# A change to a kernel

A Trainium2 kernel in raw Bass for eight cores. Each change is traced through the code before it is run; then its result is given, and at the end why.

## The inputs

From the reference program:

~~~python
D_MODEL = 1024
BATCH = 4
SEQ = 8192
DEPTH = 1
CHUNK = 64
MIX_WIDTH = D_MODEL
CONV_WIDTH = D_MODEL // 2
CONV_HEADS = 8
CONV_K = 31
GMLP_WIDTH = D_MODEL // 2
GMLP_HEADS = 8
GMLP_HEAD_DIM = GMLP_WIDTH // GMLP_HEADS
GMLP_CHUNK = 2 * CHUNK
IN_WIDTH = 2 * CONV_WIDTH + 2 * GMLP_WIDTH
D_FF = 2816
FFN_CONV_K = 3
NORM_EPS = 1e-6
LN_EPS = 1e-5
kernel_name = "hybrid_conformer_gmlp_convffn_block"
def setup_inputs(seed: int = 0) -> dict:
    key = jax.random.key(seed)
    ks = jax.random.split(key, 24)
    f32 = jnp.float32
    nrm = lambda k, s, scale: jax.random.normal(k, s, f32) * scale
    L = DEPTH
    return {
        "x": jax.random.normal(ks[0], (BATCH, SEQ, D_MODEL), f32),
        "mix_norm_g": 1.0 + nrm(ks[1], (L, D_MODEL), 0.02),
        "w_in": nrm(ks[2], (L, D_MODEL, IN_WIDTH), D_MODEL ** -0.5),
        "b_in": nrm(ks[3], (L, IN_WIDTH), 0.02),
        "conv_a_w": nrm(ks[4], (L, CONV_K, CONV_WIDTH), CONV_K ** -0.5),
        "conv_a_b": nrm(ks[5], (L, CONV_WIDTH), 0.02),
        "ln_a_g": 1.0 + nrm(ks[6], (L, CONV_WIDTH), 0.02),
        "ln_a_b": nrm(ks[7], (L, CONV_WIDTH), 0.02),
        "ln_b_g": 1.0 + nrm(ks[8], (L, GMLP_WIDTH), 0.02),
        "ln_b_b": nrm(ks[9], (L, GMLP_WIDTH), 0.02),
        "w_spatial": nrm(ks[10], (L, GMLP_HEADS, GMLP_CHUNK, GMLP_CHUNK), GMLP_CHUNK ** -0.5),
        "b_spatial": 1.0 + nrm(ks[11], (L, GMLP_HEADS, GMLP_CHUNK), 0.02),
        "w_out": nrm(ks[12], (L, MIX_WIDTH, D_MODEL), MIX_WIDTH ** -0.5),
        "ffn_norm_g": 1.0 + nrm(ks[13], (L, D_MODEL), 0.02),
        "w_up": nrm(ks[14], (L, D_MODEL, 2 * D_FF), D_MODEL ** -0.5),
        "conv_f_w": nrm(ks[15], (L, FFN_CONV_K, 2 * D_FF), FFN_CONV_K ** -0.5),
        "conv_f_b": nrm(ks[16], (L, 2 * D_FF), 0.02),
        "w_down": nrm(ks[17], (L, D_FF, D_MODEL), D_FF ** -0.5),
        "final_norm_g": 1.0 + nrm(ks[18], (D_MODEL,), 0.02),
    }
~~~

## The kernel

This version passes the check below. Parts that the changes do not touch are left out, as marked.

~~~python
import numpy as np
from contextlib import ExitStack
import concourse.bass as bass
import concourse.mybir as mybir
from concourse.bass_utils import run_bass_kernel_spmd
F32 = mybir.dt.float32
BF16 = mybir.dt.bfloat16
AF = mybir.ActivationFunctionType
ALU = mybir.AluOpType
NCORES = 8
D = 1024
SEQ = 8192
TOK = 4096
HALO = 128
TT = 512
NT = TOK // TT
DFF = 2816
NFC = DFF // 128
KD = D // 128
RMS_EPS = 1e-6
LN_EPS = 1e-5
NSLOT = 4
NSET = 3
SLOT_EL = 4096
NUNIT = 23
C_G1, C_G2, C_G3 = 0, 8, 16
C_BIN = 24
C_CB = 36
C_LAG = 40
C_LAB = 44
C_CFW = 48
C_CFB = 180
C_HM = 224
# ... lines 34 to 39 left out
EDGES = ((0, 8), (8, 16), (16, 22))
IN_COLS = {0: 512, 1: 0, 2: 1024, 3: 1536}
DN_GROUPS = ((0, 8), (8, 8), (16, 6))
G_COL = {"g1": C_G1, "g2": C_G2, "g3": C_G3}
K_MASK, K_TAPS, K_IDENT, K_TAPSF, NK = 0, 128, 256, 288, 412
def tile_len(ti):
    return HALO if ti == 0 else TT
def tile_col(ti):
# ... lines 48 to 57 stand in the diff
    return 1 - ti if ti < 2 else ti
def norm_order(which, ti):
    return [("sq", which, ti), ("stat", which, ti), ("y", which, ti, 0), ("y", which, ti, 1)]
# ... lines 61 to 77 stand in the diff
    for ti in range(1, NT + 1):
        between = {}
        def put(slot, *stages):
# ... lines 81 to 91 stand in the diff
            put(1, n3[1], n3[2])
            put(2, n3[3])
            for i in range(4):
                put(3 + i, ("store", ti - 1, (2 * i, 2 * i + 1)))
            if far <= NT:
                for i, stage in enumerate(load_x(far)):
                    put(7 + i, stage)
# ... lines 99 to 101 left out
        if nxt <= NT:
# ... lines 103 to 109 left out
            n2 = norm_order("g2", nxt)
            if far <= NT:
                n1 = norm_order("g1", far)
# ... lines 113 to 123 left out
        for slot, stage in enumerate(units):
# ... lines 125 to 132 left out
def unit_of(stage):
    if stage[0] in ("in", "out"):
        return stage[2]
    if stage[0] == "invv":
        return 3
    if stage[0] == "up":
        return 6 + stage[2]
    if stage[0] == "dn":
        return 17 + stage[2] * 3 + stage[3]
    return None
def bank_plan(order):
    count = [0] * 8
    plan = {}
    idle = list(range(8))
    def take(label, hold=False):
        b = idle.pop(0)
        if not hold:
            idle.append(b)
        count[b] += 1
        plan[label] = (b, count[b])
    def release(label):
        idle.append(plan[label][0])
    for stage in order:
        kind = stage[0]
# ... lines 157 to 172 left out
        elif kind == "st2":
            take(("mean", stage[1]), hold=True)
            take(("msq", stage[1]), hold=True)
        elif kind == "lna":
            release(("mean", stage[1]))
            release(("msq", stage[1]))
        elif kind == "out":
            for e in range(4):
                take(("out", stage[1], (stage[2] - 4) * 4 + e))
        elif kind == "up":
# ... lines 183 to 190 stand in the diff
                for i in range(4):
                    take(("dn", ti, sw * 4 + i), hold=True)
            if gi == 2:
                for i in range(4):
                    release(("dn", ti, sw * 4 + i))
    return plan
def last_group(stage):
    if stage[0] == "in":
        return stage + (3,)
    if stage[0] == "invv":
        return stage + (tile_len(stage[1]) // 128 - 1,)
# ... lines 202 to 208 stand in the diff
    dt = nc.dram_tensor
    xs_d = dt("xs", [128, KD * (HALO + TOK)], F32, kind="ExternalInput").ap()
    w_all = dt("w_all", [NUNIT, 128, SLOT_EL], F32, kind="ExternalInput").ap()
    vecs_d = dt("vecs", [128, NV], F32, kind="ExternalInput").ap()
    tiles_d = dt("tiles", [128, 512], F32, kind="ExternalInput").ap()
    cvt_d = dt("cvt", [128, 4, 512], F32, kind="ExternalInput").ap()
    small_d = dt("small", [128, NK], F32, kind="ExternalInput").ap()
    outT = dt("outT", [D, TOK], F32, kind="ExternalOutput").ap()
    scr = dt("scr", [NUNIT, 128, SLOT_EL + 64], BF16, kind="Internal").ap()
    outT_v = outT.rearrange("(k p) t -> p k t", p=128)
# ... lines 219 to 237 stand in the diff
        if casts:
            cast_total[slot] += 16
            fills.append(("cast", cast_total[slot]))
        else:
            load_total[slot] += 16
            fills.append(("load", load_total[slot]))
        if keeps[n]:
            keep_total[slot] += 16
# ... lines 246 to 248 left out
    with ExitStack() as es:
        sem = lambda name: es.enter_context(nc.semaphore(name))
# ... lines 251 to 253 left out
        w_cast = [sem(f"w_cast{i}") for i in range(NSLOT)]
        w_full = [sem(f"w_full{i}") for i in range(NSLOT)]
        w_kept = [sem(f"w_kept{i}") for i in range(NSLOT)]
        o_done = [sem(f"o_done{k}") for k in range(KD)]
        full = [sem(f"ps_full{b}") for b in range(8)]
        free = [sem(f"ps_free{b}") for b in range(8)]
        p_zero = sem("p_zero")
        d_zero = sem("d_zero")
        d_const = sem("d_const")
        d_wsm = sem("d_wsm")
        d_lbb = sem("d_lbb")
# ... lines 265 to 270 stand in the diff
        a_gv = sem("a_gv")
        d_bn = sem("d_bn")
        a_rsb = sem("a_rsb")
        d_vln = sem("d_vln")
        d_sgu = sem("d_sgu")
        d_cev = sem("d_cev")
# ... lines 277 to 289 left out
        sb = lambda name, shape, dtp: es.enter_context(nc.sbuf_tensor(name, shape, dtp))
        ring = [sb(f"ring{i}", [128, SLOT_EL], BF16) for i in range(NSLOT)]
# ... lines 292 to 294 left out
        mx = sb("mx", [128, KD, TT], BF16)
        a = sb("a", [128, 4 * (31 + TT)], BF16)
        a_i = a[:].rearrange("p (t c) -> p t c", c=4)
        a_p = a[:].rearrange("p (c t) -> p c t", c=4)
        ash = sb("ash", [128, 16 * (TT + 28)], BF16)
        ash_i = ash[:].rearrange("p (j t c) -> p j t c", j=4, c=4)
        ash_p = ash[:].rearrange("p (j c t) -> p j c t", j=4, c=4)
        cu = sb("cu", [128, 4, TT], F32)
        vt = sb("vt", [128, 4, 512], F32)
        vln = sb("vln", [128, 4, 512], BF16)
# ... lines 305 to 311 left out
        acc = [[sb(f"acc{i}{j}", [128, TT], F32) for j in range(2)] for i in range(NSET)]
        hist = sb("hist", [128, NFC, 2, 2 + 4 * NT], F32)
        bbuf = [sb(f"bb{i}", [128, TT], F32) for i in range(2)]
        ed = [sb(f"ed{i}", [128, NFC, 2, 2], F32) for i in range(2)]
        bsp = sb("bsp", [128, 4, 128], F32)
        yh = sb("yh", [128, KD, 2], BF16)
        yc_h = sb("yc_h", [128, KD, 2], BF16)
        diag = sb("diag", [128, 128, 32], BF16)
        small = acc[0][0]
# ... lines 321 to 324 left out
        wsm = sb("wsm", [128, 8, 128], BF16)
        tiles = sb("tiles_s", [128, 512], F32)
        vecs = sb("vecs_s", [128, NV], F32)
        onesm = sb("onesm", [128, 128], BF16)
# ... lines 329 to 331 left out
        rsb = sb("rsb", [128, 4], F32)
        psb = [es.enter_context(nc.psum_tensor(f"ps{i}", [128, 512], F32)) for i in range(8)]
        xh = xbuf[0][:, 0:2, :].rearrange("p a (k t) -> p (a k) t", t=HALO)
        sq2 = g[:, 0:8, :]
        y1_h = g[:, 8:10, :].rearrange("p a (k t) -> p (a k) t", t=HALO)
        mx_h = g[:, 10:12, :].rearrange("p a (k t) -> p (a k) t", t=HALO)
# ... lines 338 to 344 stand in the diff
        hc_t = acc[2][1][:, 128:376].rearrange("p (i c t) -> p i c t", i=2, c=4)
# ... lines 346 to 352 stand in the diff
        block = es.enter_context(nc.Block())
        vcol = lambda c: vecs[:, c:c + 1]
        bank = lambda label: psb[plan[label][0]]
        full_of = lambda label: (full[plan[label][0]], plan[label][1])
# ... lines 357 to 363 stand in the diff
        vt_no = lambda ti: {1: 0, 0: 4}[ti] if ti < 2 else 5 + (ti - 2) * 4
        def x_of(which, ti, k):
            if ti == 0:
                return xh[:, k, HALO - norm_len(which, ti):HALO]
            return xbuf[ti % NX][:, k, :]
        def sq_of(which, ti, k):
            if ti == 0:
                return mx_h[:, k, :] if which == "g1" else y1_h[:, k, 0:2]
            return sq2[:, k, :] if (which, ti) == ("g1", 2) else mx[:, k, :]
        rstd_of = lambda which, ti: st_r_h[:, 0:norm_len(which, ti)] if ti == 0 else st_r[:]
        y1_of = lambda ti: y1_h if ti == 0 else y1
        cu_of = lambda ti: cu_h if ti == 0 else cu
        vt_of = lambda ti: vt_h if ti == 0 else vt
        vln_of = lambda ti: vln_h if ti == 0 else vln
# ... lines 378 to 383 left out
        def unit_read(n):
            s = uses[n]
            if s[0] != "dn":
                return full_of(last_group(s))
            if s[3] == 2:
                return full_of(("dn", s[1], s[2] * 4 + 3))
            return (dn_read, 4 * (s[1] - 1) + 2 * s[2] + s[3] + 1)
        dn_read = sem("dn_read")
        @block.tensor
        def _(pe):
            def group(label, pairs, out, ready=()):
                b, n = plan[label]
                if n > 1:
                    pe.wait_ge(free[b], n - 1)
                for i, (lhsT, rhs) in enumerate(pairs):
                    if i < len(ready):
                        pe.wait_ge(*ready[i])
                    mm = pe.matmul(out, lhsT, rhs, start=(i == 0), stop=(i == len(pairs) - 1))
                mm.then_inc(full[b], 1)
            for stage in order:
                kind = stage[0]
# ... lines 405 to 411 stand in the diff
                    b, use = plan[stage]
                    if use > 1:
                        pe.wait_ge(free[b], use - 1)
                    for ch in range(4):
                        for hh in range(2):
                            for i in range(2):
                                mm = pe.matmul(psb[b][64 * hh:64 * hh + 64, ch * 128:(ch + 1) * 128],
                                               lbb[i][:, ch * 128 + hh * 64:ch * 128 + hh * 64 + 64],
                                               wsm[:, 2 * ch + hh, :], start=i == 0, stop=i == 1)
                    mm.then_inc(full[b], 1)
                elif kind == "stat":
                    _, which, ti = stage
                    T = norm_len(which, ti)
                    m = norm_no[which, ti]
                    if m == 0:
                        pe.wait_ge(d_const, 2)
                    group(stage, [(onesm[:], sq_of(which, ti, k)) for k in range(KD)], bank(stage)[:, 0:T],
# ... lines 429 to 440 stand in the diff
                    for s in range(tile_len(ti) // 128):
                        group(stage + (s,), [(y1_of(ti)[:, k, s * 128:(s + 1) * 128], w[:, k, :]) for k in range(KD)], bank(stage + (s,))[:, :])
                elif kind == "sp":
                    _, ti, ch = stage
                    nsub = tile_len(ti) // 128
                    pe.wait_ge(d_vln, vt_no(ti) + nsub)
# ... lines 447 to 464 stand in the diff
                    taken = lambda j, c0: ash_i[:, j, c0:c0 + T, ch] if interleaved(ti) else ash_p[:, j, ch, c0:c0 + T]
                    for q in range(8):
                        for j in range(4):
                            mm = pe.matmul(psb[b][32 * j:32 * j + 32, 0:T], diag[:, (4 * ch + j) * 8 + q, :],
                                           taken(j, 4 * q), start=q == 0, stop=q == 7, tile_position=(0, 32 * j))
                    mm.then_inc(full[b], 1)
                elif kind == "st2":
                    ti = stage[1]
                    T = late_len(ti)
                    sums = [("mean", ti), ("msq", ti)]
                    for ch in range(4):
# ... lines 476 to 479 left out
                        for i, label in enumerate(sums):
                            b, use = plan[label]
                            if ch == 0 and use > 1:
                                pe.wait_ge(free[b], use - 1)
                            mm = pe.matmul(psb[b][:, 0:T], ones5[:], yc_of(ti)[:, 4 * i + ch, :], start=ch == 0, stop=ch == 3)
                            if ch == 3:
                                mm.then_inc(full[b], 1)
                elif kind == "out":
                    _, ti, u = stage
                    T = late_len(ti)
# ... lines 490 to 495 left out
                elif kind == "up":
                    _, ti, j = stage
                    w = slot_w(n)
                    for pr in range(2):
                        jj = 2 * j + pr
                        wg = lambda k: w[:, k, 2 * pr * 128:(2 * pr + 1) * 128]
                        wv = lambda k: w[:, k, (2 * pr + 1) * 128:(2 * pr + 2) * 128]
# ... lines 503 to 522 stand in the diff
                    for i in range(4):
                        b, use = plan[("dn", ti, sw * 4 + i)]
                        if gi == 0 and use > 1:
                            pe.wait_ge(free[b], use - 1)
                        for c in range(cnt):
                            mm = pe.matmul(psb[b][:, :], rv[:, c, i * 128:(i + 1) * 128], g[:, f0 + c, :],
                                           start=f0 + c == 0, stop=f0 + c == NFC - 1)
                        if gi == 2 and i < 3:
                            mm.then_inc(full[b], 1)
                    if gi < 2:
                        mm.then_inc(dn_read, 1)
                    else:
                        mm.then_inc(full[b], 1)
        @block.scalar
        def _(act):
            def gate_tail(ti, jj):
# ... lines 539 to 544 stand in the diff
                    _, which, ti = stage
                    m = norm_no[which, ti]
                    if m > 0:
                        before = [x for x in norm_no if norm_no[x] == m - 1][0]
                        act.wait_ge(*full_of(("stat",) + before))
                    if which == "g1":
                        if ti > 2:
                            act.wait_ge(*full_of(("out", ti - 1, 7)))
# ... lines 553 to 562 left out
                elif kind == "y" and stage[3] == 0:
                    _, which, ti, _ = stage
                    T = norm_len(which, ti)
# ... lines 566 to 570 left out
                    elif ti > 0:
                        act.wait_ge(d_y, m * KD)
                    act.wait_ge(*full_of(label))
                    act.activation(out=rstd, in_=bank(label)[:, 0:T], func=AF.Ln, bias=vcol(C_EPSR),
                                   scale=1.0).then_inc(rsem(label), 1)
                    act.wait_ge(*free_of(label))
# ... lines 577 to 592 stand in the diff
                    for s in range(tile_len(ti) // 128):
                        act.wait_ge(*free_of(stage + (s,)))
                        act.activation(out=vt_of(ti)[:, s, :], in_=vt_of(ti)[:, s, :], func=AF.Gelu).then_inc(a_gv, 1)
                elif kind == "vln":
                    ti = stage[1]
                    nsub = tile_len(ti) // 128
                    act.wait_ge(d_bn, 2 * (vt_no(ti) + nsub))
                    _, var, rs = bn_of(ti)
                    if ti > 1:
                        act.wait_ge(d_vln, vt_no(ti))
                    act.activation(out=rs[:, 0:nsub], in_=var[:, 0:nsub, 1], func=AF.Ln, bias=vcol(C_EPSL),
                                   scale=1.0).then_inc(a_rsb, 1)
                    act.wait_ge(a_rsb, 2 * turn(ti) + 1)
                    act.activation(out=rs[:, 0:nsub], in_=rs[:, 0:nsub], func=AF.Exp, scale=-0.5).then_inc(a_rsb, 1)
                elif kind == "conv":
                    _, ti, ch = stage
                    T = tile_len(ti)
# ... lines 610 to 617 stand in the diff
                    act.activation(out=yc_of(ti)[:, 4 + ch, :], in_=src, func=AF.Square, bias=vcol(C_CB + ch),
                                   scale=1.0).then_inc(rsem(stage), 1)
                elif kind == "lna":
                    ti = stage[1]
                    _, var, rs = ln_of(ti)
                    act.wait_ge(*free_of(("msq", ti)))
# ... lines 624 to 627 left out
                    act.activation(out=rs, in_=rs, func=AF.Exp, scale=-0.5).then_inc(a_ra, 1)
                    for ch in range(4):
                        act.wait_ge(d_lna, 8 * turn(ti) + 2 * ch + 2)
                        act.activation(out=mix_of(ti, ch), in_=cc_of(ti, ch), func=AF.Silu, bias=vcol(C_LAB + ch),
                                       scale=vcol(C_LAG + ch)).then_inc(a_silu, 1)
                elif kind == "up":
                    _, ti, j = stage
                    for jj in (2 * j, 2 * j + 1):
# ... lines 636 to 645 stand in the diff
                        if no >= NSET:
                            act.wait_ge(p_g, no - NSET + 1)
                        act.activation(out=ag[:, 2:TT], in_=bank(gate)[:, 2:TT], func=AF.Identity,
                                       bias=vcol(C_CFB + jj), scale=vcol(C_CFW + 88 + jj))
                        act.activation(out=bbuf[jj % 2][:, 2:TT], in_=bank(gate)[:, 1:TT - 1], func=AF.Identity, bias=0.0,
                                       scale=vcol(C_CFW + 44 + jj)).then_inc(a_up, 1)
                        act.wait_ge(*full_of(val))
                        act.activation(out=av[:, 2:TT], in_=bank(val)[:, 2:TT], func=AF.Identity,
                                       bias=vcol(C_CFB + NFC + jj), scale=vcol(C_CFW + 88 + NFC + jj)).then_inc(a_up, 1)
                        if jj > 0:
# ... lines 656 to 661 stand in the diff
                    act.wait_ge(p_edge, 18 * (ti - 1) + 6 * grp + 6)
                    act.activation(out=ed[1][:, f0:f1, 0, :], in_=ed[0][:, f0:f1, 0, :], func=AF.Silu).then_inc(a_edge, 1)
        @block.vector
        def _(dve):
            dve.memset(onesm[:], 1.0 / D).then_inc(d_const, 1)
            dve.memset(ones5[:], 1.0 / 512).then_inc(d_const, 1)
            for stage in order:
# ... lines 669 to 683 left out
                elif kind == "y":
# ... lines 685 to 687 left out
                    for k in range(4 * half, 4 * half + 4):
                        src = x_of(which, ti, k)
                        if which == "g3":
                            dst = src
                            dve.wait_ge(*free_of(("dn", ti, k)))
                        elif which == "g1":
                            dst = y1_of(ti)[:, k, :]
                        else:
                            dst = yh[:, k, :] if ti == 0 else y[:, k, :]
                            dve.wait_ge(*free_of(("out", ti, k)))
                        dve.scalar_tensor_tensor(out=dst, in0=src, scalar=vcol(G_COL[which] + k), in1=rstd_of(which, ti),
                                                 op0=ALU.mult, op1=ALU.mult).then_inc(d_y, 1)
# ... lines 700 to 713 stand in the diff
                    sums, var, _ = bn_of(ti)
                    if ti == 1:
                        dve.wait_ge(*free_of(("bsp",)))
                    nsub = tile_len(ti) // 128
                    for s in range(nsub + 1):
                        if s < nsub:
                            label = stage + (s,)
                            dve.wait_ge(*full_of(label))
# ... lines 722 to 728 left out
                elif kind == "vln":
# ... lines 730 to 732 left out
                    for s in range(tile_len(ti) // 128):
                        dve.tensor_scalar(out=vln_of(ti)[:, s, :], in0=vt_of(ti)[:, s, :], scalar1=var[:, s, 0:1], scalar2=rs[:, s:s + 1],
                                          op0=ALU.subtract, op1=ALU.mult).then_inc(d_vln, 1)
                elif kind == "sp":
# ... lines 737 to 742 stand in the diff
                    if ch == 0:
# ... lines 744 to 757 stand in the diff
                        dve.wait_ge(*free_of(("in", 0, 1, e)))
                    dve.tensor_scalar(out=a_i[:, 0:30, :], in0=a_h[:, HALO - 30:HALO, :], scalar1=vcol(C_HM),
# ... lines 760 to 766 stand in the diff
                        dve.memset(a_p[:, 0:3, 30 + TT], 0.0).then_inc(d_zero, 1)
                    dve.tensor_copy(out=new, in_=old).then_inc(d_cev, 1)
                elif kind == "hconv":
                    for i in range(2):
                        dve.tensor_tensor(out=hc_t[:, i, :, :], in0=a_h[:, HALO - 32 + i:HALO - 1 + i, :].rearrange("p t c -> p c t"),
                                          in1=taps_f, op=ALU.mult).then_inc(d_hconv, 1)
                    dve.wait_ge(d_hconv, 2)
                    dve.tensor_reduce(out=hc_s, in_=hc_t, op=ALU.add, axis=mybir.AxisListType.X).then_inc(d_hconv, 1)
# ... lines 775 to 780 left out
                elif kind == "lna":
                    ti = stage[1]
                    T = late_len(ti)
# ... lines 784 to 829 left out
                elif kind == "dn" and stage[3] == 2:
                    _, ti, sw, _ = stage
                    for dc in range(sw * 4, sw * 4 + 4):
# ... lines 833 to 836 left out
                        dve.tensor_tensor(out=dst, in0=dst, in1=bank(label)[:, :], op=ALU.add).then_inc(rsem(label), 1)
        @block.gpsimd
        def _(pool):
            def gate_mul(ti, jj):
                ag, av = acc[set_of(ti, jj)]
                pool.wait_ge(a_gate, up_no(ti, jj) + 1)
                pool.wait_ge(*free_of(("val", ti, jj)))
                if jj == 0 and ti > 1:
# ... lines 845 to 867 stand in the diff
                        ag = acc[set_of(ti, jj)][0]
                        pool.wait_ge(*free_of(("gate", ti, jj)))
                        pool.tensor_tensor(out=ag[:, 2:TT], in0=ag[:, 2:TT], in1=bbuf[jj % 2][:, 2:TT], op=ALU.add).then_inc(p_add, 1)
                        if jj > 0:
# ... lines 872 to 874 left out
                elif kind == "edge":
                    _, ti, grp = stage
                    f0, f1 = EDGES[grp]
                    h0 = 4 * (ti - 1)
                    e0 = 18 * (ti - 1) + 6 * grp
                    spread = lambda c: (vecs[:, c:c + 44].rearrange("p (v j) -> p j v", v=2)[:, f0:f1, :]
                                        .unsqueeze(3).to_broadcast([128, f1 - f0, 2, 2]))
                    raw = lambda tap: hist[:, f0:f1, :, h0 + tap:h0 + tap + 2]
# ... lines 883 to 889 stand in the diff
                            pool.wait_ge(p_edge, e0 + 3)
                        pool.tensor_tensor(out=e_term, in0=raw(tap), in1=spread(C_CFW + 44 * tap), op=ALU.mult).then_inc(p_edge, 1)
                        pool.wait_ge(p_edge, e0 + 2 * tap)
                        pool.tensor_tensor(out=e_sum, in0=e_sum, in1=e_term, op=ALU.add).then_inc(p_edge, 1)
                    pool.wait_ge(p_edge, e0 + 5)
                    pool.tensor_tensor(out=e_sum, in0=e_sum, in1=spread(C_CFB), op=ALU.add).then_inc(p_edge, 1)
                elif kind == "edgemul":
                    _, ti, grp = stage
                    f0, f1 = EDGES[grp]
                    no = 3 * (ti - 1) + grp + 1
                    pool.wait_ge(p_edge, 6 * no)
                    pool.wait_ge(a_edge, no)
                    pool.tensor_tensor(out=g[:, f0:f1, 0:2], in0=ed[1][:, f0:f1, 0, :], in1=ed[0][:, f0:f1, 1, :],
                                      op=ALU.mult).then_inc(p_edgemul, 1)
        @block.sync
# ... lines 905 to 928 stand in the diff
                    loaded += 1
                if kind == "keep":
                    for n in range(NSLOT):
                        keep(n)
                if kind == "shift":
                    ti = stage[1]
                    T = tile_len(ti)
                    sp.wait_ge(d_cev, ti)
                    if ti == 1:
                        sp.wait_ge(p_zero, 1)
                    else:
                        sp.wait_ge(*full_of(("conv", ti - 1, 3)))
                    if interleaved(ti - 1) and not interleaved(ti):
                        sp.wait_ge(d_zero, 1)
                    for e in range(4):
# ... lines 944 to 949 stand in the diff
                                dst, src = ash_p[32 * r:32 * r + 32, j, :, :], a_p[32 * j:32 * j + 32, :, r:r + T + 28]
                            sp.dma_start(out=dst, in_=src).then_inc(s_shift, 16)
                elif kind == "lx":
                    _, ti, part = stage
                    T = tile_len(ti)
                    k = 2 * part
# ... lines 956 to 961 stand in the diff
                        sp.wait_ge(o_done[k], 16 * (ti - NX))
                        sp.wait_ge(o_done[k + 1], 16 * (ti - NX))
                    kn = 2 if ti else KD
# ... lines 965 to 971 stand in the diff
                    _, ti, ks = stage
                    oc = (ti - 1) * TT
                    for k in ks:
                        sp.wait_ge(d_y, norm_no["g3", ti] * KD + k + 1)
                        sp.dma_start(out=outT_v[:, k, oc:oc + TT], in_=xbuf[ti % NX][:, k, :]).then_inc(o_done[k], 16)
            for k in range(KD):
                sp.wait_ge(o_done[k], 16 * NT)
# ... lines 979 to 982 left out
    for u, c0 in IN_COLS.items():
# ... lines 984 to 1023 left out
    small = np.empty((128, NK), np.float32)
# ... lines 1025 to 1032 left out
        t0 = half * TOK
# ... lines 1034 to 1055 left out
~~~

## The check

Each version is built for the chip and then run in the instruction-level simulator with its race detector on. The run must end, and the outputs must be finite and agree with the reference within bounds. A version can fail by a data race, a semaphore race, a deadlock, NaN or inf, wrong values, a read of memory that it has not written, or a refusal by the build. The simulator fills memory that was never written with NaN and refuses most reads of bytes that still belong to an earlier tile. The race detector takes semaphore waits and drains, with what follows from them, as order. Queue order serves between TensorE's matmuls and transposes, except in the row-tile case below; on another engine it does not order a compute instruction's write after an earlier compute instruction's read, whatever the distance. It also counts as data races, when nothing orders them, two engines on one PSUM bank and 32-partition quadrant, reads included; two matmuls from different row tiles of one tiling mode into one bank and quadrant; and two Pool instructions in which different Q7 cores both read or both write the same 16 partitions, the cores being counted from each operand's start partition. A wait on an engine's compute instruction covers its earlier compute instructions. Most reads of SBUF or PSUM bytes last written under another tensor's name are refused, padding included.

## Change 1, to the kernel above

~~~diff
--- before.py
+++ after.py
@@ -48,10 +48,12 @@
     return 0 if ti == 0 else HALO + (ti - 1) * TT
 def late_len(ti):
     return 2 if ti == 0 else TT
+def first_col(ti, u):
+    return 0 if ti else (HALO - 32 if u < 2 else HALO - 2)
 def norm_len(which, ti):
     return late_len(ti) if which == "g2" else tile_len(ti)
 def kept_late(u):
-    return u >= 17 or (u >= 6 and u % 2 == 1)
+    return u >= 17 or u in (4, 5) or (u >= 6 and u % 2 == 1)
 def interleaved(ti):
     return ti <= 2
 def turn(ti):
@@ -61,17 +63,17 @@
 def load_x(ti):
     return [("lx", ti, part) for part in range(4 if ti else 1)]
 def start_order():
-    order = load_x(1) + load_x(0)
     n1, n0, n2 = norm_order("g1", 1), norm_order("g1", 0), norm_order("g1", 2)
-    order += [n1[0], n1[1], n1[2], n1[3], n0[0], n0[1], n0[2], n0[3]]
-    order += [("in", 1, 0), ("in", 0, 0), ("in", 0, 1), ("cev", 0), ("in", 1, 1)]
-    order += load_x(2) + [("shift", 1), ("keep",), ("wsm",), ("diag",)]
-    order += [("in", 1, 2), ("in", 0, 2), ("bsp",), ("invv", 1), ("invv", 0), ("vln", 1), ("vln", 0), n2[0]]
-    order += [("sp", 1, ch) for ch in range(4)] + [("hconv",)] + [("sp", 0, ch) for ch in range(4)] + [n2[1], n2[2], n2[3], ("cev", 1)]
-    order += [("conv", 1, ch) for ch in range(4)] + [("st2", 1), ("st2", 0), ("lna", 1), ("lna", 0), ("in", 2, 0)]
+    order = load_x(1) + load_x(0) + n1 + [n0[0], ("in", 1, 0)] + n0[1:]
+    order += [("in", 1, 1), ("in", 0, 0), ("in", 0, 1), ("cev", 0), ("shift", 1)]
+    order += load_x(2) + [("keep",), ("wsm",), ("diag",)]
+    order += [("in", 1, 2), ("in", 0, 2), ("bsp",), ("invv", 1), ("invv", 0), ("vln", 1), ("vln", 0), ("hconv",), ("cev", 1)]
+    order += [n2[0]] + [("conv", 1, ch) for ch in range(3)] + [n2[1]] + [("sp", 1, ch) for ch in range(4)]
+    order += [n2[2], n2[3], ("conv", 1, 3), ("st2", 1), ("lna", 1), ("in", 2, 0)]
+    order += [("sp", 0, ch) for ch in range(4)] + [("st2", 0), ("lna", 0), ("in", 2, 1), ("shift", 2)]
     order += [("out", 1, 4), ("out", 0, 4), ("out", 1, 5), ("out", 0, 5)]
     m1, m0 = norm_order("g2", 1), norm_order("g2", 0)
-    order += [m1[0], m0[0], ("in", 2, 1), m1[1], m0[1], m1[2], m1[3], m0[2], m0[3], ("in", 2, 2), ("shift", 2)]
+    order += [m1[0], m0[0], ("in", 2, 2), m1[1], m0[1], m1[2], m1[3], m0[2], m0[3], ("invv", 2)]
     return order
 def stage_order():
     order = start_order()
@@ -81,11 +83,10 @@
             between.setdefault(slot, []).extend(stages)
         nxt, far = ti + 1, ti + 2
         if ti == 1:
-            put(0, ("invv", 2))
             put(1, ("vln", 2))
             put(2, ("cev", 2))
             for i, stage in enumerate(load_x(3)):
-                put(i, stage)
+                put(8 + i, stage)
         else:
             n3 = norm_order("g3", ti - 1)
             put(0, n3[0])
@@ -183,8 +184,8 @@
             for jj in (2 * stage[2], 2 * stage[2] + 1):
                 take(("gate", stage[1], jj))
                 take(("val", stage[1], jj))
-                if stage[1] == 1:
-                    take(("yh", jj))
+            if stage[1] == 1:
+                take(("yh", stage[2]))
         elif kind == "dn":
             _, ti, sw, gi = stage
             if gi == 0:
@@ -202,7 +203,7 @@
     if stage[0] == "out":
         return ("out", stage[1], (stage[2] - 4) * 4 + 3)
     if stage[0] == "up":
-        return ("yh", 2 * stage[2] + 1) if stage[1] == 1 else ("val", stage[1], 2 * stage[2] + 1)
+        return ("yh", stage[2]) if stage[1] == 1 else ("val", stage[1], 2 * stage[2] + 1)
     return None
 def build_nc():
     nc = bass.Bass("TRN2", target_bir_lowering=False)
@@ -219,19 +220,30 @@
     order = stage_order()
     plan = bank_plan(order)
     norm_no = {s[1:]: m for m, s in enumerate(x for x in order if x[0] == "sq")}
-    uses, use_no = [], {}
-    for s in order:
-        if unit_of(s) is None:
+    uses, use_no, last_at = [], {}, []
+    for i, s in enumerate(order):
+        u = unit_of(s)
+        if u is None:
             continue
-        if uses and unit_of(uses[-1]) == unit_of(s):
-            uses[-1] = s
+        held = [n for n, x in enumerate(uses) if unit_of(x) == u]
+        if held and (held[-1] == len(uses) - 1 or (s[0] == "in" and s[1] <= 2 and u < 2)):
+            n = held[-1]
+            uses[n], last_at[n] = s, i
         else:
+            n = len(uses)
             uses.append(s)
-        use_no[s] = len(uses) - 1
+            last_at.append(i)
+        use_no[s] = n
+    slot_of, prior, holder = list(range(NSLOT)), [None] * NSLOT, list(range(NSLOT))
+    for n in range(NSLOT, len(uses)):
+        slot = min(range(NSLOT), key=lambda i: last_at[holder[i]])
+        slot_of.append(slot)
+        prior.append(holder[slot])
+        holder[slot] = n
     fills, keeps, kept_count, scratch = [], [], [], {}
     cast_total, load_total, keep_total, seen = [0] * NSLOT, [0] * NSLOT, [0] * NSLOT, [0] * NUNIT
     for n, s in enumerate(uses):
-        u, slot = unit_of(s), n % NSLOT
+        u, slot = unit_of(s), slot_of[n]
         casts = seen[u] == 0 or (seen[u] == 1 and kept_late(u))
         keeps.append(seen[u] == (1 if kept_late(u) else 0))
         seen[u] += 1
@@ -265,6 +277,7 @@
         d_diag = sem("d_diag")
         d_hconv = sem("d_hconv")
         s_shift = sem("s_shift")
+        s_half = sem("s_half")
         a_sq = sem("a_sq")
         a_rstd = sem("a_rstd")
         d_y = sem("d_y")
@@ -338,7 +351,7 @@
         vln_h = g[:, 12:13, :]
         a_h = g[:, 13, :].rearrange("p (t c) -> p t c", c=4)
         yc1 = g[:, 14:22, :]
-        cc1 = (vt[:, 0, :], acc[0][1][:], acc[1][0][:], small[:])
+        cc1 = (acc[0][1][:], acc[1][0][:], small[:], vt[:, 0, :])
         cu_h = acc[1][1][:].rearrange("p (c t) -> p c t", c=4)
         vt_h = acc[2][0][:].unsqueeze(1)
         st_r_h = acc[2][1][:, 0:HALO]
@@ -346,7 +359,7 @@
         hc_s = acc[2][1][:, 376:384].rearrange("p (i c) -> p i c", i=2)
         cc_h = acc[2][1][:, 384:392].rearrange("p (c i) -> p c i", c=4)
         st_mu_h, st_t_h, st_ra_h = acc[2][1][:, 392:394], acc[2][1][:, 394:396], acc[2][1][:, 396:398]
-        sg_h = bbuf[0][:, 0:HALO]
+        sg_h = bbuf[0][:, 0:2]
         bst_h = bbuf[1][:, 0:6].unsqueeze(1)
         bag_h = bbuf[1][:, 6:8].unsqueeze(1)
         rsb_h = bbuf[1][:, 8:9]
@@ -357,7 +370,7 @@
         free_of = lambda label: (free[plan[label][0]], plan[label][1])
         fsem = lambda label: full[plan[label][0]]
         rsem = lambda label: free[plan[label][0]]
-        slot_w = lambda n: ring[n % NSLOT][:].rearrange("p (k e) -> p k e", k=KD)
+        slot_w = lambda n: ring[slot_of[n]][:].rearrange("p (k e) -> p k e", k=KD)
         up_no = lambda ti, jj: (ti - 1) * NFC + jj
         set_of = lambda ti, jj: up_no(ti, jj) % NSET
         x_loads = lambda ti, part: ti // NX + (1 if ti % NX or part == 0 else 0)
@@ -405,7 +418,7 @@
                 n = use_no.get(stage)
                 if n is not None:
                     how, count = fills[n]
-                    pe.wait_ge((w_cast if how == "cast" else w_full)[n % NSLOT], count)
+                    pe.wait_ge((w_cast if how == "cast" else w_full)[slot_of[n]], count)
                 if kind == "bsp":
                     pe.wait_ge(d_lbb, 2)
                     pe.wait_ge(d_wsm, 8)
@@ -429,12 +442,13 @@
                           [(a_sq, m * KD + k + 1) for k in range(KD)])
                 elif kind == "in":
                     _, ti, u = stage
+                    c0 = first_col(ti, u)
                     T = tile_len(ti)
                     w = slot_w(n)
                     for e in range(4):
                         label = stage + (e,)
                         normed = [(d_y, norm_no["g1", ti] * KD + k + 1) for k in range(KD)] if u == 0 and e == 0 else ()
-                        group(label, [(w[:, k, e * 128:(e + 1) * 128], y1_of(ti)[:, k, :]) for k in range(KD)], bank(label)[:, 0:T], normed)
+                        group(label, [(w[:, k, e * 128:(e + 1) * 128], y1_of(ti)[:, k, c0:T]) for k in range(KD)], bank(label)[:, 0:T - c0], normed)
                 elif kind == "invv":
                     ti = stage[1]
                     w = slot_w(n)
@@ -447,18 +461,20 @@
                     b, use = plan[stage]
                     if use > 1:
                         pe.wait_ge(free[b], use - 1)
+                    t0 = first_col(ti, 2)
                     for s in range(nsub):
                         for hh in range(2):
                             c0 = ch * 128 + hh * 64
-                            mm = pe.matmul(psb[b][64 * hh:64 * hh + 64, s * 128:(s + 1) * 128], vln_of(ti)[:, s, c0:c0 + 64],
-                                           wsm[:, 2 * ch + hh, :], start=True, stop=True)
+                            mm = pe.matmul(psb[b][64 * hh:64 * hh + 64, s * 128:(s + 1) * 128 - t0], vln_of(ti)[:, s, c0:c0 + 64],
+                                           wsm[:, 2 * ch + hh, t0:128], start=True, stop=True)
                     mm.then_inc(full[b], 1)
                 elif kind == "conv":
                     _, ti, ch = stage
                     T = tile_len(ti)
                     if ti == 1:
                         pe.wait_ge(d_diag, 1)
-                    pe.wait_ge(s_shift, 16 * 16 * ti)
+                        pe.wait_ge(s_half, 16 * 8)
+                    pe.wait_ge(s_shift, 16 * (16 * ti - 8))
                     b, use = plan[stage]
                     if use > 1:
                         pe.wait_ge(free[b], use - 1)
@@ -503,20 +519,21 @@
                         normed = [(d_y, norm_no["g2", ti] * KD + k + 1) for k in range(KD)] if jj == 0 else ()
                         group(("gate", ti, jj), [(wg(k), y[:, k, :]) for k in range(KD)], bank(("gate", ti, jj))[:, :], normed)
                         group(("val", ti, jj), [(wv(k), y[:, k, :]) for k in range(KD)], bank(("val", ti, jj))[:, :])
-                        if ti == 1:
-                            b, use = plan[("yh", jj)]
-                            if jj == 0:
-                                pe.wait_ge(d_y, norm_no["g2", 0] * KD + KD)
-                            if use > 1:
-                                pe.wait_ge(free[b], use - 1)
-                            for v, wf in ((0, wg), (1, wv)):
-                                for k in range(KD):
-                                    mm = pe.matmul(psb[b][:, 2 * v:2 * v + 2], wf(k), yh[:, k, :], start=k == 0, stop=k == KD - 1)
-                            mm.then_inc(full[b], 1)
+                    if ti == 1:
+                        b, use = plan[("yh", j)]
+                        if j == 0:
+                            pe.wait_ge(d_y, norm_no["g2", 0] * KD + KD)
+                        if use > 1:
+                            pe.wait_ge(free[b], use - 1)
+                        for i in range(4):
+                            for k in range(KD):
+                                mm = pe.matmul(psb[b][:, 2 * i:2 * i + 2], w[:, k, i * 128:(i + 1) * 128], yh[:, k, :],
+                                               start=k == 0, stop=k == KD - 1)
+                        mm.then_inc(full[b], 1)
                 elif kind == "dn":
                     _, ti, sw, gi = stage
                     f0, cnt = DN_GROUPS[gi]
-                    rv = ring[n % NSLOT][:, 0:cnt * 512].rearrange("p (c e) -> p c e", c=cnt)
+                    rv = ring[slot_of[n]][:, 0:cnt * 512].rearrange("p (c e) -> p c e", c=cnt)
                     if sw == 0:
                         pe.wait_ge(p_g, up_no(ti, f0 + cnt - 1) + 1)
                         pe.wait_ge(p_edgemul, 3 * (ti - 1) + gi + 1)
@@ -539,6 +556,8 @@
                 ag = acc[set_of(ti, jj)][0]
                 act.wait_ge(p_add, up_no(ti, jj) + 1)
                 act.activation(out=ag[:, 2:TT], in_=ag[:, 2:TT], func=AF.Silu).then_inc(a_gate, 1)
+            act.wait_ge(d_const, 1)
+            act.activation(out=rsb[:, 0:1], in_=onesm[:, 0:1], func=AF.Square)
             for stage in order:
                 kind = stage[0]
                 if kind == "sq":
@@ -577,16 +596,17 @@
                     act.activation(out=rstd, in_=rstd, func=AF.Exp, scale=-0.5).then_inc(a_rstd, 1)
                 elif kind == "in" and stage[2] in (0, 2):
                     _, ti, u = stage
+                    c0 = first_col(ti, u)
                     T = tile_len(ti)
                     for e in range(4):
                         label = stage + (e,)
                         act.wait_ge(*full_of(label))
                         if u == 0:
-                            act.activation(out=cu_of(ti)[:, e, :], in_=bank(label)[:, 0:T], func=AF.Sigmoid,
+                            act.activation(out=cu_of(ti)[:, e, c0:T], in_=bank(label)[:, 0:T - c0], func=AF.Sigmoid,
                                            bias=vcol(C_BIN + 4 + e), scale=1.0).then_inc(rsem(label), 1)
                         else:
                             act.wait_ge(*free_of(("in", ti, 1, e)))
-                            act.activation(out=cu_of(ti)[:, e, :], in_=bank(label)[:, 0:T], func=AF.Gelu,
+                            act.activation(out=cu_of(ti)[:, e, c0:T], in_=bank(label)[:, 0:T - c0], func=AF.Gelu,
                                            bias=vcol(C_BIN + 8 + e), scale=1.0).then_inc(rsem(label), 1)
                 elif kind == "invv":
                     ti = stage[1]
@@ -610,8 +630,10 @@
                     act.wait_ge(*full_of(stage))
                     if ti > 1:
                         act.wait_ge(d_sgu, turn(ti) * 4 + ch + 1)
+                    elif ch == 2:
+                        act.wait_ge(d_hconv, 2)
                     elif ch == 3:
-                        act.wait_ge(d_hconv, 2)
+                        act.wait_ge(d_vln, vt_no(1) + 1)
                     src = bank(stage)[:, 0:T]
                     act.activation(out=cc_of(ti, ch), in_=src, func=AF.Identity, bias=vcol(C_CB + ch), scale=1.0)
                     act.activation(out=yc_of(ti)[:, ch, :], in_=src, func=AF.Identity, bias=vcol(C_CB + ch), scale=1.0)
@@ -636,10 +658,6 @@
                         no = up_no(ti, jj)
                         ag, av = acc[set_of(ti, jj)]
                         gate, val = ("gate", ti, jj), ("val", ti, jj)
-                        if ti == 1:
-                            act.wait_ge(*full_of(("yh", jj)))
-                            act.activation(out=hist[:, jj, :, 0:2], in_=bank(("yh", jj))[:, 0:4].rearrange("p (a b) -> p a b", a=2),
-                                           func=AF.Identity, bias=0.0, scale=vcol(C_HM)).then_inc(rsem(("yh", jj)), 1)
                         act.wait_ge(*full_of(gate))
                         if no >= 2:
                             act.wait_ge(p_add, no - 1)
@@ -656,6 +674,11 @@
                             gate_tail(ti, jj - 1)
                         if jj == NFC - 1:
                             gate_tail(ti, jj)
+                    if ti == 1:
+                        act.wait_ge(*full_of(("yh", j)))
+                        act.activation(out=hist[:, 2 * j:2 * j + 2, :, 0:2],
+                                       in_=bank(("yh", j))[:, 0:8].rearrange("p (j a b) -> p j a b", j=2, a=2),
+                                       func=AF.Identity, bias=0.0, scale=vcol(C_HM)).then_inc(rsem(("yh", j)), 1)
                 elif kind == "edgemul":
                     _, ti, grp = stage
                     f0, f1 = EDGES[grp]
@@ -700,14 +723,15 @@
                 elif kind == "in" and stage[2] == 1:
                     ti = stage[1]
                     T = tile_len(ti)
-                    if ti > 0:
+                    c0 = first_col(ti, 1)
+                    if ti > 1:
                         dve.wait_ge(d_cev, ti)
                     for e in range(4):
                         label = stage + (e,)
                         dve.wait_ge(*free_of(("in", ti, 0, e)))
                         dve.wait_ge(*full_of(label))
-                        dve.scalar_tensor_tensor(out=a_h[:, :, e] if ti == 0 else a_i[:, 30:30 + T, e] if interleaved(ti) else a_p[:, e, 30:30 + T], in0=bank(label)[:, 0:T],
-                                                 scalar=vcol(C_BIN + e), in1=cu_of(ti)[:, e, :], op0=ALU.add, op1=ALU.mult).then_inc(rsem(label), 1)
+                        dve.scalar_tensor_tensor(out=a_h[:, c0:T, e] if ti == 0 else a_i[:, 30:30 + T, e] if interleaved(ti) else a_p[:, e, 30:30 + T], in0=bank(label)[:, 0:T - c0],
+                                                 scalar=vcol(C_BIN + e), in1=cu_of(ti)[:, e, c0:T], op0=ALU.add, op1=ALU.mult).then_inc(rsem(label), 1)
                 elif kind == "invv":
                     ti = stage[1]
                     v = vt_of(ti)
@@ -737,6 +761,7 @@
                     _, ti, ch = stage
                     T = tile_len(ti)
                     nsub = T // 128
+                    t0 = first_col(ti, 2)
                     sg = sg_h if ti == 0 else st_t
                     label = stage
                     dve.wait_ge(*full_of(label))
@@ -744,14 +769,14 @@
                         dve.wait_ge(*free_of(("bsp",)))
                     else:
                         dve.wait_ge(d_sgu, turn(ti) * 4 + ch)
-                    dve.scalar_tensor_tensor(out=sg.rearrange("p (s t) -> p s t", t=128),
-                                             in0=bank(label)[:, 0:T].rearrange("p (s t) -> p s t", t=128),
+                    dve.scalar_tensor_tensor(out=sg.rearrange("p (s t) -> p s t", s=nsub),
+                                             in0=bank(label)[:, 0:T - t0].rearrange("p (s t) -> p s t", s=nsub),
                                              scalar=vcol(C_LBG + ch),
-                                             in1=bsp[:, ch, :].unsqueeze(1).to_broadcast([128, nsub, 128]),
+                                             in1=bsp[:, ch, t0:128].unsqueeze(1).to_broadcast([128, nsub, 128 - t0]),
                                              op0=ALU.mult, op1=ALU.add).then_inc(rsem(label), 1)
                     dve.wait_ge(*free_of(label))
                     dve.wait_ge(*free_of(("in", ti, 2, ch)))
-                    dve.tensor_tensor(out=(mx_h if ti == 0 else mx)[:, 4 + ch, :], in0=sg, in1=cu_of(ti)[:, ch, :],
+                    dve.tensor_tensor(out=(mx_h if ti == 0 else mx)[:, 4 + ch, t0:T], in0=sg, in1=cu_of(ti)[:, ch, t0:T],
                                       op=ALU.mult).then_inc(d_sgu, 1)
                 elif kind == "cev" and stage[1] == 0:
                     for e in range(4):
@@ -760,7 +785,8 @@
                                       scalar2=None, op0=ALU.mult).then_inc(d_cev, 1)
                 elif kind == "cev":
                     ti = stage[1]
-                    dve.wait_ge(s_shift, 16 * 16 * ti)
+                    dve.wait_ge(s_half, 16 * 8)
+                    dve.wait_ge(s_shift, 16 * (16 * ti - 8))
                     old = a_i[:, TT:TT + 30, :].rearrange("p t c -> p c t") if interleaved(ti) else a_p[:, :, TT:TT + 30]
                     new = a_i[:, 0:30, :].rearrange("p t c -> p c t") if interleaved(ti + 1) else a_p[:, :, 0:30]
                     if interleaved(ti) and not interleaved(ti + 1):
@@ -845,23 +871,32 @@
                     pool.wait_ge(*full_of(("dn", ti - 1, 7)))
                 pool.tensor_tensor(out=g[:, jj, 2:TT], in0=ag[:, 2:TT], in1=av[:, 2:TT], op=ALU.mult).then_inc(p_g, 1)
             loaded = 0
-            for part in range(3):
+            for part in range(2):
                 pool.wait_ge(x_in[1][part], 16)
-            for stage in order:
+            for at, stage in enumerate(order):
                 kind = stage[0]
                 n = use_no.get(stage)
-                while n is not None and loaded < min(n + NSLOT, len(uses)):
-                    slot = loaded % NSLOT
+                while n is not None and loaded < len(uses) and (loaded < NSLOT or last_at[prior[loaded]] < at):
+                    slot = slot_of[loaded]
                     u = unit_of(uses[loaded])
                     if fills[loaded][0] == "cast":
                         if loaded >= NSLOT:
-                            pool.wait_ge(*unit_read(loaded - NSLOT))
-                            if kept_count[loaded - NSLOT]:
-                                pool.wait_ge(w_kept[slot], kept_count[loaded - NSLOT])
+                            pool.wait_ge(*unit_read(prior[loaded]))
+                            if kept_count[prior[loaded]]:
+                                pool.wait_ge(w_kept[slot], kept_count[prior[loaded]])
                         pool.dma_start(out=ring[slot][:, 0:unit_cols(u)], in_=w_all[u, :, 0:unit_cols(u)]).then_inc(w_cast[slot], 16)
                     loaded += 1
                     if loaded == NSLOT:
                         pool.memset(a_i[:, 30 + TT, :], 0.0).then_inc(p_zero, 1)
+                if kind == "shift" and stage[1] == 1:
+                    pool.wait_ge(d_cev, 1)
+                    pool.wait_ge(p_zero, 1)
+                    for e in range(4):
+                        pool.wait_ge(*free_of(("in", 1, 1, e)))
+                    for r in range(4):
+                        for j in (1, 3):
+                            pool.dma_start(out=ash_i[32 * r:32 * r + 32, j, :, :],
+                                           in_=a_i[32 * j:32 * j + 32, r:r + TT + 28, :]).then_inc(s_half, 16)
                 if kind == "up":
                     _, ti, j = stage
                     for jj in (2 * j, 2 * j + 1):
@@ -883,7 +918,7 @@
                     e_sum, e_term = ed[0][:, f0:f1, :, :], ed[1][:, f0:f1, :, :]
                     pool.wait_ge(d_hist, 2 * NFC * (ti - 1) + 2 * f1)
                     if ti == 1:
-                        pool.wait_ge(*free_of(("yh", f1 - 1)))
+                        pool.wait_ge(*free_of(("yh", (f1 - 1) // 2)))
                     pool.tensor_tensor(out=e_sum, in0=raw(0), in1=spread(C_CFW), op=ALU.mult).then_inc(p_edge, 1)
                     for tap in (1, 2):
                         if tap == 2:
@@ -905,24 +940,24 @@
         def _(sp):
             sp.dma_start(out=vecs[:], in_=vecs_d).then_inc(cst_vecs, 16)
             def keep(n):
-                u, slot = unit_of(uses[n]), n % NSLOT
+                u, slot = unit_of(uses[n]), slot_of[n]
                 sp.wait_ge(w_cast[slot], fills[n][1])
                 sp.dma_start(out=scr[u, :, 0:unit_cols(u)], in_=ring[slot][:, 0:unit_cols(u)]).then_inc(w_kept[slot], 16)
             loaded, kept = NSLOT, NSLOT
-            for stage in order:
+            for at, stage in enumerate(order):
                 kind = stage[0]
                 n = use_no.get(stage)
                 while n is not None and kept <= n:
                     if keeps[kept]:
                         keep(kept)
                     kept += 1
-                while n is not None and n >= 2 and loaded < min(n + NSLOT, len(uses)):
+                while n is not None and loaded < len(uses) and last_at[prior[loaded]] < at:
                     u = unit_of(uses[loaded])
-                    slot = loaded % NSLOT
+                    slot = slot_of[loaded]
                     if fills[loaded][0] == "load":
-                        sp.wait_ge(*unit_read(loaded - NSLOT))
-                        if kept_count[loaded - NSLOT]:
-                            sp.wait_ge(w_kept[slot], kept_count[loaded - NSLOT])
+                        sp.wait_ge(*unit_read(prior[loaded]))
+                        if kept_count[prior[loaded]]:
+                            sp.wait_ge(w_kept[slot], kept_count[prior[loaded]])
                         home, count = scratch[u]
                         sp.wait_ge(w_kept[home], count)
                         sp.dma_start(out=ring[slot][:, 0:unit_cols(u)], in_=scr[u, :, 0:unit_cols(u)]).then_inc(w_full[slot], 16)
@@ -944,6 +979,8 @@
                         sp.wait_ge(*free_of(("in", ti, 1, e)))
                     for r in range(4):
                         for j in range(4):
+                            if ti == 1 and j % 2:
+                                continue
                             if interleaved(ti):
                                 dst, src = ash_i[32 * r:32 * r + 32, j, :, :], a_i[32 * j:32 * j + 32, r:r + T + 28, :]
                             else:
@@ -956,6 +993,8 @@
                     c0 = KD * tile_col(ti) + k * T
                     if ti == 2 and part == 0:
                         sp.wait_ge(w_cast[NSLOT - 1], 16)
+                    if ti == 0:
+                        sp.wait_ge(w_cast[0], 16)
                     if ti == NX:
                         sp.wait_ge(d_y, norm_no["g2", 0] * KD + KD)
                     if ti > NX:
@@ -965,7 +1004,6 @@
                     dst = xbuf[ti % NX][:, k:k + 2, :] if ti else xh
                     sp.dma_start(out=dst, in_=xs_d[:, c0:c0 + kn * T].rearrange("p (k t) -> p k t", t=T)).then_inc(x_in[ti % NX][part], 16)
                     if ti == 0:
-                        sp.wait_ge(w_cast[0], 16)
                         for cdst, csrc in ((vt[:], cvt_d), (small[:, 0:NK], small_d), (tiles[:], tiles_d)):
                             sp.dma_start(out=cdst, in_=csrc).then_inc(cst, 16)
                 elif kind == "store":
~~~

### Trace

1. Hunks in order.
- `first_col`: halo tile projects 32 columns for units 0 and 1, 2 columns for unit 2. `kept_late` gains units 4, 5.
- `start_order`: stages reordered; `invv 2` moves in; `load_x(3)` goes to slots 8..11.
- `bank_plan`/`last_group`: one `yh` label per up unit.
- Ring: `uses` merges units 0/1 over tiles 1, 0, 2; `slot_of`, `prior`, `last_at` replace modulo slots.
- `s_half`; `cc1` rotated; `sg_h` two wide.
- PE: `in`, `sp`, `conv`, `yh` shapes and waits. ACT: warm-up on `rsb`, `c0` slices, conv waits, late `hist` copy. DVE: `c0`, `t0`, `cev`.
- Pool/SP: load conditions, half of shift 1 on Pool, `yh` edge wait, early `w_cast[0]` wait.

2. Does the halo narrowing leave a read of unwritten columns? `a_h[:, 96:128, e]` is written. `cev 0` reads 98:128; `hconv` reads 96:127 and 97:128. `cu_h` is written at 96:128, then 126:128 by Gelu, and `sp 0` reads 126:128. For `sp 0`, `nsub`=1, so PSUM columns are 0:2, `wsm[..., 126:128]`, `bsp[:, ch, 126:128]`, `sg_h` [128,1,2]; for full tiles 4x128 as before. The tail of `mx_h` is written at 126:128, the last two halo columns, which fits `late_len` 2; the `out 0` operand is on left-out lines.

3. Slots by hand. n0 = unit 0 (last use `in 2 0`), n1 = unit 1 (`in 2 1`), n2 = unit 2 (`in 0 2`), n3 = unit 3 (`invv 0`). n4 (out 4) takes slot 2, prior n2; n5 slot 3, prior n3; n6 (`in 2 2`) slot 0, prior n0; n7 (`invv 2`) slot 1, prior n1; n8 (up 0) slot 2, prior n4; n9 slot 3, prior n5. Each prior's last use precedes the new first use, so the loops issue each fill by its stage. `unit_read` uses the updated `uses[n]`, so n0 waits for `("in",2,0,3)`. Thereafter uses end in ascending order and the choice is the old rotation; at the tail nothing new appears.

4. Can fills deadlock? Pool casts n4 at `invv 1`, waiting on `in 0 2`, after its shift. n6 is an SP load at `in 2 1`; its scratch was kept by the `keep` stage. Units 4 and 5 cast on their first two uses and keep on the second; SP issues that keep at its own stage through `kept <= n`, ahead of any load that waits on it. Cast and load counts follow `slot`, and the PE waits use `slot_of[n]`. No cycle shows.

5. Shift split. SP issues j=0,2 for tile 1: 8 DMAs, `s_shift` 128. Pool issues j=1,3: `s_half` 128. Tile 2 adds 256: 384 = 16*(32-8), as `conv` and `cev` ask; the last tile, 8, asks 16*120. Pool waits for `d_cev` 1, `p_zero` 1 and all four `in 1 1` frees, and reads columns up to 3+540=543, the zero column included. `cev 1` waits for both halves, and `in 2 1` waits for `d_cev` 2 before overwriting `a_i`. SP's shift 2 waits for `conv(1,3)`, so no early increments meet the 128 wait. The Trainium skill says a DMA has landed only at its full count; the waits are on full counts.

6. `in 1 1` drops its `d_cev` wait. It writes columns 30:542; `cev 0` writes 0:30. Disjoint, so closed.

7. `cc1`: ch 2 overwrites `small` after `d_hconv` 2, and PE's `d_diag` wait covers the diagonal build through `full_of(stage)`. ch 3 overwrites `vt[:,0,:]` after `d_vln` 1, which is the first normalisation's read. `invv 2` rewrites `vt` on DVE after `lna 1`: ACT's silu reads precede the ACT rstd for g2, which the DVE `y` stages need first. Closed.

8. `st_t` is both `sg` in `sp 1` and the full-tile temporary. Formerly `sp 0` ch 1 waited for `d_sgu` 5 before `lna 1`; now `sp 0` comes after. Is `lna 1`'s write ordered after `sp 1` ch 3's read? ACT conv of tile 1 does not wait on `d_sgu`, and bank frees are raised by the first DVE operation, before the read. is replaced: On VectorE the check does not take queue order to order a compute instruction's write after an earlier compute instruction's read, so queue order is not enough. The body of `lna` is on left-out lines. A wait there on any later DVE increment, such as the mean copy's, would cover the read. Printed lines neither prove nor refute it; this stays a residual risk.

9. `cu`: ACT's `in 2 0` writes it after `lna 1`, whose `d_lna` waits cover `sp 1`'s DVE reads. `y1`: `n2` rstd waits on stat 2, which follows `invv 0` on PE. Both close.

10. `yh`: one bank holds columns 0:8; i=0..3 is gate, value, gate, value, matching `(j a b)`. Each `start` clears bits, not data, as the Trainium skill says, and each group finishes before the next starts. The bank take order equals PE order. Edge waits become yh 3, 7, 10, the right last units. Moving the g2-0 `d_y` wait after jj=1 does not matter for `acc[2]`, whose first write at jj=2 is after that PE wait; `acc[1][1]` (`cu_h`) is covered by the g2-1 waits.

11. Warm-up: ACT reads `onesm` after `d_const` 1, the first DVE memset; `rsb` is rewritten by ACT only after DVE `d_bn` waits whose chain includes later ACT increments. Legal operands.

12. `lx 0` now waits `w_cast[0]` 16 before its DMA; Pool needs only tile 1's parts 0 and 1, queued earlier on SP. No cycle. `load_x(2)` after shift 1 waits only on tile 1 work; its reader `n2[0]` is later.

13. Weighing: counts, slots, shapes and bank order agree. The riskiest visible new access is the Pool half shift into `ash`, closed by PE's `s_half` 128. Unclosed is `st_t` in `lna 1`, resting on unprinted lines; a data race there is the likeliest failure. The forecast is a pass.

Verdict before the run: it passes the check (chance of passing: 72 in 100).

### Result

The version passed the check. It also gave the right result on a Trainium2 chip.

## Why change 1 passed

A near version failed with a data race:

~~~text
RaceCondition: Single-core race (core 0)
READ(a) without proper synchronization with prior op WRITE(a) which is Pool instruction #9, but this READ is only synchronized with Pool instructions through #4. The current op is SDMA packets on SWDGE queue 0 (qPoolDynamic) engines 0,1,2,3,4,5,6,7,8,9,10,11,12,13,14,15 (#10 on engine 0).
Prior Instruction I-15202 :  PL Memset out=[dt.bfloat16@a_set+2168:[[2172, 128], [1, 4]]] mode=Const constant=0  update:S[p_zero]++1
[cut]
~~~

From that version to this one:

~~~diff
--- before.py
+++ after.py
@@ -891,4 +891,5 @@
                 if kind == "shift" and stage[1] == 1:
                     pool.wait_ge(d_cev, 1)
+                    pool.wait_ge(p_zero, 1)
                     for e in range(4):
                         pool.wait_ge(*free_of(("in", 1, 1, e)))
~~~

The riskiest point is the half of shift 1 that the change gives to Pool. Pool itself writes the zero column with `pool.memset(a_i[:, 30 + TT, :], 0.0).then_inc(p_zero, 1)`, then issues DMAs whose source is `a_i[32 * j:32 * j + 32, r:r + TT + 28, :]`. Column 542 of 543 starts at element 4*542 = 2168, which is the `a_set+2168` of the message, with row step 2172. Only r=3, columns 3 to 542, reaches it.

The near version differs only by the missing `pool.wait_ge(p_zero, 1)`. Its message names the Memset that updates `S[p_zero]` as Pool #9, and the reader as packets on `qPoolDynamic` synchronised with Pool only through #4. The waits on `d_cev` and the bank frees order DVE's writes, not this memset. Before the change SP issued all sixteen DMAs under `sp.wait_ge(p_zero, 1)`; moving eight to Pool required that wait again.

The deciding rule comes from the message and the Trainium skill's GPSIMD page: an instruction's completion gates whatever waits on its semaphore, and does not hold back the next Pool instruction. The issuing queue is therefore no order here. A stale column on a chip without the wait: not run.

The trace in hindsight. The forecast was right. Step 5 decided it by listing `p_zero` 1 among Pool's waits and the zero column among the reads, without saying that the queue alone would not order them.

Step 13 is incomplete in "closed by PE's `s_half` 128": that wait orders `ash`'s reader after the DMAs, which closes the write into `ash`; the DMAs' read of the zero column of `a` is closed by `pool.wait_ge(p_zero, 1)`.

Step 12 is false in "waits only on tile 1 work": shift 1 waits for `d_cev` 1, raised by `cev 0` of the halo tile, and `lx` of tile 2 part 0 for `w_cast[NSLOT - 1]` 16.

Step 8 rested on the left-out `lna` lines and step 2 on the left-out `out` lines; the pass settles both doubts for the simulator, and the chip run gave right results.

To carry over. When DMAs move to the Pool queue that also wrote part of their source, check that a Pool wait or an explicit drain covers that write before issuing them; a consumer's wait on the DMAs does not order their reads after that write.
